# A change to a kernel

A Trainium2 kernel in raw Bass. Each change is traced through the code before it is run; then its result is given, and at the end why.

## The inputs

From the reference program:

~~~python
D_MODEL = 1024
BATCH = 1
SEQ = 256
DEPTH = 2
N_MEM = 256
D_FF = 2816
EPS = 1e-6
GLA_HEADS = 4
GLA_DK = D_MODEL // 2 // GLA_HEADS
GLA_DV = D_MODEL // GLA_HEADS
GLA_GATE_RANK = 16
GLA_GATE_TAU = 16.0
GLA_CHUNK = 64
MLA_HEADS = 8
MLA_Q_RANK = 384
MLA_KV_RANK = 256
MLA_NOPE = 128
MLA_ROPE = 64
MLA_DV = 128
ROPE_BASE = 10000.0
Q_BLOCK = 128
MEM_HEADS = 4
MEM_DH = 128
MEM_Q_WIDTH = MEM_HEADS * MEM_DH
MIX_WIDTH = D_MODEL + MEM_Q_WIDTH
GLA_WIDTHS = (GLA_HEADS * GLA_DK, GLA_HEADS * GLA_DK, GLA_HEADS * GLA_DV,
              GLA_GATE_RANK, GLA_HEADS * GLA_DV, MEM_Q_WIDTH)
GLA_IN = sum(GLA_WIDTHS)
GLA_SPLITS = tuple(int(c) for c in np.cumsum(GLA_WIDTHS)[:-1])
MLA_WIDTHS = (MLA_Q_RANK, MLA_KV_RANK, MLA_ROPE, MEM_Q_WIDTH)
MLA_IN = sum(MLA_WIDTHS)
MLA_SPLITS = tuple(int(c) for c in np.cumsum(MLA_WIDTHS)[:-1])
N_GLA = (DEPTH + 1) // 2
N_MLA = DEPTH // 2
DEPTH_2 = 1
D_MIX = D_MODEL
D_LRU = D_MIX // 2
LRU_HEADS = 8
CONV_WIDTH = 4
LRU_C = 8.0
def setup_inputs(seed=0):
    out = dict(first_inputs(seed))
    for name, value in second_inputs(seed + 1).items():
        if name != "x":
            out[name + "_2"] = value
    return out
def setup_inputs(seed=0):
    import zlib
    import numpy as np
    out = dict(_drawn_inputs(seed))
    spreads = {}
    factors = {'ffn1_norm': 3.083,
     'ffn2_norm': 3.936,
     'mem_norm': 7.709,
     'memq_norm': 8.0,
     'memk_norm': 8.0,
     'gla_out_norm': 4.093,
     'mla_q_norm': 8.0,
     'mla_kv_norm': 8.0,
     'mla_qn_norm': 8.0,
     'mla_qr_norm': 8.0,
     'mla_kn_norm': 8.0,
     'mla_kr_norm': 8.0,
     'norm1_g_2': 4.01,
     'conv_b_2': 3.542,
     'lru_ba_f_2': 29.041,
     'lru_bx_f_2': 27.014,
     'lru_ba_b_2': 33.028,
     'lru_bx_b_2': 21.443,
     'norm2_g_2': 4.974,
     'normf_g_2': 22.856}
    for name, (base, spread) in spreads.items():
        noise = np.random.default_rng([zlib.crc32(name.encode()), seed]).standard_normal(out[name].shape)
        drawn = base * np.exp(spread * noise) if base else spread * noise
        out[name] = __import__('jax').numpy.asarray(drawn.astype(out[name].dtype))
    for name, factor in factors.items():
        out[name] = (out[name] * factor).astype(out[name].dtype)
    return out
~~~

## The kernel

This version passes the check below. Parts that the changes do not touch are left out, as marked.

~~~python
from contextlib import ExitStack
import concourse.bass as bass
from concourse import mybir
import numpy as np
ALU = mybir.AluOpType
ACT = mybir.ActivationFunctionType
AX = mybir.AxisListType
F32 = mybir.dt.float32
F32R = mybir.dt.float32r
BF16 = mybir.dt.bfloat16
I32 = mybir.dt.int32
P = 128
D = 1024
KD = D // P
T = 256
TT = T // P
FF = 2816
EPS = 1e-6
HALF = 512
CW = 256
NCH = FF // CW
N_EVEN, N_ODD = (NCH + 1) // 2, NCH // 2
NFFN = 4
GH, GDK, GDV, GRANK, GC = 4, 128, 256, 16, 64
# ... lines 25 to 34 left out
NE, CAP, FE = 16, 32, 2048
# ... lines 36 to 39 left out
SLOT = 2048
# ... lines 41 to 44 left out
def _pack(names):
    at = 0
# ... lines 47 to 85 left out
def fourier_constants():
# ... lines 87 to 90 left out
    scale = 1.0 / np.sqrt(T * P)
# ... lines 92 to 94 left out
def program(nc, A, out):
    ctx = ExitStack()
    with ctx:
        def sem(name):
            return ctx.enter_context(nc.semaphore(name))
        def place(name, n):
            at = -(-nc.sbuf_base // 32) * 32
            return ctx.enter_context(nc.sbuf_tensor(name, [P, n], F32)), at
        ARENA = 18328
        bulk, bulk_at = place("bulk", 10 * SLOT + ARENA)
        keep, keep_at = place("keep", 52736 - 10 * SLOT - ARENA)
# ... lines 106 to 109 left out
        def words(n):
            at = top[0]
# ... lines 112 to 114 left out
        xT = words(KD * T).rearrange("p (k t) -> p k t", k=KD)
        xn = words(TT * D).rearrange("p (t d) -> p t d", t=TT)
        xnT = words(KD * T).rearrange("p (k t) -> p k t", k=KD)
        ffnbuf = words(4 * 2 * CW)
        gate_sb = ffnbuf[:, 0:4 * CW].rearrange("p (b j t) -> p b j t", b=2, j=2)
        hid = ffnbuf[:, 4 * CW:8 * CW].rearrange("p (b j t) -> p b j t", b=2, j=2)
        memhat = words(KD * T).rearrange("p (k t) -> p k t", k=KD)
        memT = words(KD * T).rearrange("p (k t) -> p k t", k=KD)
# ... lines 123 to 134 left out
        xs = sq.rearrange("p (k t) -> p k t", k=KD)
        up_sb = sq[:, 2 * T:4 * T].rearrange("p (j t) -> p j t", j=2)
        rcol = small[:, 28:30]
        rounded = {}
        def hi(ap):
            n = 1
            for d in ap.shape[1:]:
                n *= d
            at = (bulk_at if ap.tensor.name == bulk.name else keep_at) + 4 * ap.offset
            key = (at, n)
            if key not in rounded:
                rounded[key] = nc.alloc_sbuf_tensor_at(f"part{at}", [P, n], F32R, offset=at)
# ... lines 147 to 152 stand in the diff
            return vec[:, base + i:base + i + 1]
        ps = ctx.enter_context(nc.psum_tensor("ps", [P, 8, HALF], F32))
        def bank(b):
            return ps[:, b, :]
        ybank = ps[:, 4:8, :].rearrange("p (t h) n -> p t h n", t=TT)
        def yT(k):
            return ps[:, 4 + k // 2, (k % 2) * T:(k % 2 + 1) * T]
# ... lines 160 to 190 left out
        gu_used = sem("gu_used")
        dn_used = sem("dn_used")
        gu_hi = sem("gu_hi")
# ... lines 194 to 200 stand in the diff
        hid_hi = sem("hid_hi")
        hid_ready = sem("hid_ready")
        y_done = sem("y_done")
# ... lines 204 to 220 left out
        sum_done = sem("sum_done")
# ... lines 222 to 306 left out
        def out_of(name):
            _, _, eng, n = where[name]
            return (act_out if eng == "act" else dve_out), n
        def tbank(name):
            return bank(where[name][1])
# ... lines 312 to 458 left out
        def mix_slot_free(eng, n):
# ... lines 460 to 466 left out
            L = what[-1]
# ... lines 468 to 483 left out
        for key in mix_slots[:-len(WOUT2)] + LATE + mix_slots[-len(WOUT2):]:
# ... lines 485 to 488 left out
            if what in ("wout0", "wout1"):
                L = int(what[-1])
# ... lines 491 to 531 left out
        def flat(ap):
            return ap.rearrange("p a b -> p (a b)")
        def v3(off, a, b):
# ... lines 535 to 540 stand in the diff
        catT = v3(0, CAT, T)
        catT_hi = v3(3072, CAT, T)
        memH = v3(15376, KD, T)
# ... lines 544 to 549 left out
        pp = memT.rearrange("p k t -> p (k t)").rearrange("p (b t m) -> p b t m", b=4, t=TT)
# ... lines 551 to 554 left out
        alow_w = view(17664, KD * GRANK).rearrange("p (k c) -> p k c", k=KD)
        alow_hi = view(18048, KD * GRANK).rearrange("p (k c) -> p k c", k=KD)
# ... lines 557 to 601 left out
        def after(eng, used, f, c):
            if isinstance(c, int) and c < 2 and f != 2:
                if f:
                    eng.wait_ge(used, NCH * f)
            else:
                eng.wait_ge(used, NCH * f + c - 1)
# ... lines 608 to 617 left out
        def _(sp):
            def w8(w, c0, n):
                return w.rearrange("(k p) n -> p k n", p=P)[:, :, c0:c0 + n]
            def gu_loads(f, c, b):
                L, second = f // 2, f % 2
                wg, wu = [A[f"ffn{second + 1}_w_{n}"][L] for n in ("gate", "up")]
                after(sp, gu_used, f, c)
                if f % 2 and isinstance(c, int) and c == 1:
                    sp.wait_ge(wout_used, (3, CAT // 2 + 3)[f // 2])
                for i, w in enumerate((wg, wu)):
                    src = w.rearrange("(k p) n -> p k n", p=P)[:, :, bass.ds(c * CW, CW)]
                    landing = gate0_loaded if isinstance(c, int) and f == c == i == 0 else gu_ready[b]
                    sp.dma_start(slot(3 * b + i).rearrange("p (k n) -> p k n", k=KD), src).then_inc(landing, 16)
            def dn_load(f, c, b):
                wd = A[f"ffn{f % 2 + 1}_w_down"][f // 2]
                after(sp, dn_used, f, c)
                if f % 2 and isinstance(c, int) and c == 1:
# ... lines 635 to 643 stand in the diff
                    gu_loads(0, 0, p)
                    sp.dma_start(cst[:, P:NCONST], A["const"][:, P:NCONST]).then_inc(const_loaded, 16)
                    sp.dma_start(alow_w, A["vecs"][:, NVA + NVB:NVEC].rearrange("p (k c) -> p k c", k=KD)).then_inc(alow_loaded, 16)
                    gu_loads(0, 1, 1 - p)
                    dn_load(0, 0, p)
# ... lines 649 to 660 stand in the diff
                    what, i = key
                    if what == "none":
                        continue
# ... lines 664 to 666 left out
                    if what.startswith("memkv"):
                        dst, src = s.rearrange("p (k n) -> p k n", k=KD), w8(A["mem_w_kv"][int(what[-1])], i * CW, CW)
                    elif what == "gla":
                        dst, src = s.rearrange("p (k n) -> p k n", k=KD), w8(A["gla_w_in"][0], i, CW)
                    elif what == "mla":
                        dst, src = s.rearrange("p (k n) -> p k n", k=KD)[:, :, 0:i[1]], w8(A["mla_w_in"][0], i[0], i[1])
# ... lines 673 to 675 left out
                    elif what == "uq":
# ... lines 677 to 680 left out
                        for dst, c, width in parts[:-1]:
                            src = w8(A["mla_w_uq"][0], i * 384 + c, width)
                            sp.dma_start(dst, src).then_inc(mix_ready[n % MIX_SLOTS], 16)
                        dst, c, width = parts[-1]
                        src = w8(A["mla_w_uq"][0], i * 384 + c, width)
                    elif what == "ukv":
                        dst = s.rearrange("p (k n) -> p k n", k=2)
                        src = w8(A["mla_w_ukv"][0], i * D, D)
                    elif what == "win2":
                        dst, src = s.rearrange("p (k n) -> p k n", k=KD), w8(A["w_in_2"], i * CW, CW)
                    elif what == "wout2":
                        dst = s.rearrange("p (j n) -> p j n", j=2)
                        src = A["w_out_2"].rearrange("(c j p) n -> c p j n", p=P, j=2)[i]
                    else:
                        dst = s.rearrange("p (j n) -> p j n", j=2)
                        src = A["w_out"][int(what[-1])].rearrange("(c j p) n -> c p j n", p=P, j=2)[i]
                    sp.dma_start(dst, src).then_inc(mix_ready[n % MIX_SLOTS], 16)
# ... lines 698 to 716 left out
            sp.wait_ge(gu_used, NFFN * NCH)
# ... lines 718 to 720 left out
            sp.wait_ge(dn_used, NFFN * NCH)
# ... lines 722 to 748 left out
            for h, landing in ((0, moe_ready[wide_of(47)]), (1, moe_last)):
                dst = wide(wide_of(47)).rearrange("p (b n) -> p b n", b=4)[:, :, h * HALF:(h + 1) * HALF]
                sp.dma_start(dst, w[:, :, h * HALF:(h + 1) * HALF]).then_inc(landing, 16)
# ... lines 752 to 757 left out
        GAINS = [("ffn1", 0), ("mix", 0), ("ffn2", 0), ("ffn1", 8), ("mix", 8), ("ffn2", 8), ("norm1", 0), ("norm2", 0)]
# ... lines 759 to 815 left out
        def _(pe):
# ... lines 817 to 821 left out
            def fed(n, b):
                pe.wait_ge(xnT_dve, 4 * n + b + 1)
            def mean_square(n, to):
                pe.wait_ge(sum_done, n + 1)
                return pe.matmul(to[:, 0:T], mean, sq[:, 0:T], start=True, stop=True)
            def zero_y():
                for b in range(4, 8):
                    pe.matmul(bank(b), zero_bf[0:1, 0:P], zero_bf[0:1, :], start=True, stop=False,
                              skip_group_check=True)
            def ffn(f):
                n, p = (0, 2, 3, 5)[f], PAR[f]
                q = 1 - p
                def terms(b, i, j, k):
# ... lines 835 to 852 stand in the diff
                        if m == 0 and i == 1:
                            pe.wait_ge(gu_hi, 2)
                        if m == 2:
                            pe.wait_ge(gu_split, i + 1)
                        for k in range(KD):
                            if m == i == 0 and k == KD // 2:
                                pe.wait_ge(gu_hi, 1)
                            if m == i == 0 and k % 2 == 0:
                                pe.wait_ge(xnT_act, k // 2 + 1)
                            if m == 1 and i == 0 and k % 2 == 0:
# ... lines 863 to 887 stand in the diff
                    w_l, w_h = [hi(s).rearrange("p (j n) -> p j n", j=2) for s in (slot(3 * b + 2), w_hi(f, b, 2))]
                    for d in range(KD):
                        for j in range(2):
                            wl, wh = [w[:, j, d * P:(d + 1) * P] for w in (w_l, w_h)]
                            h_h, h_l = hi(hid)[:, b, j, :], hi(hid_lo)[:, b, j, :]
                            for m, (w_, h_) in enumerate(((wh, h_h), (wh, h_l), (wl, h_h))):
                                ins = pe.matmul(yT(d), w_, h_, start=(first and d % 2 == j == m == 0),
                                                stop=(last and j == 1 and m == 2), skip_group_check=True)
# ... lines 896 to 899 left out
                def first_mean():
                    pe.wait_ge(const_loaded, 16)
                    mean_square(0, bank(4)).then_inc(rsum_done, 1)
# ... lines 903 to 928 left out
                    ins = pe.matmul(tbank(name)[:, 0:T], w[:, k, c0:c0 + P], src[:, k, :],
                                    start=(k == 0), stop=(k == kn - 1))
                return ins
            def weights(key, k=KD):
                pe.wait_ge(mix_split, split_no[key] + 1)
                return [hi(s).rearrange("p (k n) -> p k n", k=k) for s in (mix_hi_part(key), mslot(key))]
            XNT, MEM = (hi(xnT), hi(xT_lo)), (hi(memH), hi(memT))
            def turned_split(name, w, c0, src):
                y = tbank(name)[:, 0:T]
                for k in range(KD):
                    w_h, w_l = w[0][:, k, c0:c0 + P], w[1][:, k, c0:c0 + P]
                    pe.matmul(y, w_h, src[0][:, k, :], start=(k == 0), stop=False)
                    pe.matmul(y, w_h, src[1][:, k, :], start=False, stop=False)
                    ins = pe.matmul(y, w_l, src[0][:, k, :], start=False, stop=(k == KD - 1))
                return ins
            def rows_split(name, w, src, t):
                y = tbank(name)[:, 0:CW]
                for k in range(KD):
                    x_h, x_l = [part[:, k, t * P:(t + 1) * P] for part in src]
                    pe.matmul(y, x_h, w[0][:, k, :], start=(k == 0), stop=False)
                    pe.matmul(y, x_h, w[1][:, k, :], start=False, stop=False)
# ... lines 950 to 964 left out
            def piece(name):
                _, sq, _, vals, m, _ = pieces[piece_no[name]]
# ... lines 967 to 976 left out
            def head_turn(kind, h):
                tag, n, causal_, _, _, before = kind
# ... lines 979 to 987 left out
            def head_values(kind, values, h):
                tag, n, causal_, _, _, before = kind
                begin(f"{tag}.pv{h}")
                pe.wait_ge(*out_of(f"{tag}.tr{h}"))
                for mt in range(TT):
                    q0 = P if causal_ and mt else 0
                    ins = pe.matmul(tbank(f"{tag}.pv{h}")[:, q0:T], values[:, mt, h * P:(h + 1) * P],
                                    pT[:, h % 2, mt * T + q0:(mt + 1) * T], start=(mt == 0), stop=(mt == 1),
                                    skip_group_check=True)
# ... lines 997 to 1062 left out
            fed(1, 3)
            for w, c0 in (("q", 0), ("k", 512)):
                for h in range(GH):
                    wt = weights(("gla", c0 + (h // 2) * CW))
                    begin(f"{w}{h}")
                    end(turned_split(f"{w}{h}", wt, (h % 2) * P, XNT))
            begin("al")
            pe.wait_ge(alow_split, 1)
            for k in range(KD):
                for m, (w_, x_) in enumerate(((alow_hi, xnT), (alow_hi, xT_lo), (alow_w, xnT))):
                    ins = pe.matmul(tbank("al")[0:GRANK, 0:T], hi(w_)[:, k, :], hi(x_)[:, k, :], start=(k == m == 0),
                                    stop=(k == KD - 1 and m == 2))
            end(ins)
            pe.wait_ge(alpha_loaded, 16)
            pe.wait_ge(*out_of("al"))
            for h in range(GH):
                begin(f"la{h}")
                end(pe.matmul(tbank(f"la{h}")[:, 0:T], alpha_w[0:GRANK, h * GDK:(h + 1) * GDK], al_T[0:GRANK, :],
                              start=True, stop=True))
            for w, c0 in (("v", 1024), ("r", 2064)):
                for s in range(4):
                    wt = weights(("gla", c0 + s * CW))
                    for t in range(TT):
                        begin(f"{w}{s}{t}")
                        end(rows_split(f"{w}{s}{t}", wt, XNT, t))
# ... lines 1088 to 1244 left out
            for k in range(KD):
                if k % 2 == 0:
                    fed(6, k // 2)
                for i in range(CT):
                    w_h, w_l = [part[:, k, (i % 2) * P:(i % 2 + 1) * P] for part in wl[i // 2]]
# ... lines 1250 to 1280 left out
            for i in range(CT):
                begin(f"fb{i}")
                pe.wait_ge(*out_of(f"fa{i}1"))
                for cs in range(2):
                    for t in range(TT):
                        at = 2 * P + (2 * cs + t) * T
# ... lines 1287 to 1291 left out
            def logits(b):
                pe.wait_ge(x_ready, 4 * 7 + b + 1)
                for k in (2 * b, 2 * b + 1):
                    g = k % 4 * CAP
                    pe.matmul(tbank("lo")[g:g + CAP, 0:T], rw[:, k, :], xT[:, k, :], start=(k < 4), stop=False,
                              skip_group_check=True)
# ... lines 1298 to 1346 left out
            for i, (t, m, of) in enumerate(((0, tri, 0), (1, ones, 0), (1, tri, 1))):
                ins = pe.matmul(tbank("cum")[:, t * NE:(t + 1) * NE], m, mask[:, of, :], start=(i == 0), stop=(i != 1),
                                skip_group_check=True)
# ... lines 1350 to 1353 left out
            def gather(e, pieces=range(KD), first=False):
                pe.wait_ge(onehot_ready, e + 1)
                for k in pieces:
                    for t in range(TT):
                        b = bank(2) if first and k >= 2 else bank(1)
                        ins = pe.matmul(b[:, T + k * CAP:T + (k + 1) * CAP], xn[:, t, k * P:(k + 1) * P], S1[:, t, :],
                                        start=(t == 0 and k in (0, 2 if first else 0)), stop=(t == TT - 1),
                                        skip_group_check=True)
# ... lines 1362 to 1365 left out
            def combine(e, h, tiles=range(TT)):
                pe.wait_ge((eo_act, eo_dve)[h], e + 1)
                for t in tiles:
                    ins = pe.matmul(ybank[:, t, h, :], pe_T[:, t, :], eout[:, h, :], start=False, stop=False,
                                    skip_group_check=True)
                    ins.then_inc(y_done if h == 0 or t == 0 else cmb_done, 1)
            def expert(e, n0, q, first=False, third=False):
                def landed_wide(i):
                    n = n0 + i
                    pe.wait_ge(moe_ready[wide_of(n)], 16 * load_turn(n) + (36 // RING * 16 * q if q is not None else 0))
# ... lines 1376 to 1440 left out
            with pe.Fori(0, 5) as q:
                for r in range(3):
                    expert(3 * q + 1 + r, 12 + 12 * r, q, first=(r == 0), third=(r == 2))
        @block.scalar
        def _(act):
# ... lines 1446 to 1450 left out
            def feed(n, late=True):
                gname, g0 = GAINS[n]
                for b in range(4):
                    act.wait_ge(x_ready, 4 * n + b + 1)
                    if late:
                        for k in (2 * b, 2 * b + 1):
                            ins = act.activation(hi(xnT)[:, k, :], xT[:, k, :], ACT.Copy, scale=vcol(gname, g0 + k))
                        ins.then_inc(xnT_act, 1)
                    squares(b)
            def squares(b):
                act.activation(sq[:, b * 2 * T:(b + 1) * 2 * T], flat(xT[:, 2 * b:2 * b + 2, :]),
                               ACT.Square).then_inc(nsq_done, 1)
            def root(of):
                act.activation(rrow, of, ACT.Sqrt, bias=epsc).then_inc(r_root, 1)
            def feed_normed(n):
                gname, g0 = GAINS[n]
                for b in range(4):
                    act.wait_ge(xs_done, 4 * (1, 4).index(n) + b + 1)
                    for k in (2 * b, 2 * b + 1):
                        ins = act.activation(hi(xnT)[:, k, :], xs[:, k, :], ACT.Copy, scale=vcol(gname, g0 + k))
                    ins.then_inc(xnT_act, 1)
            def split_gu(f, c, b):
                gu_landed(act, f, c, b)
                after(act, gu_used, f, c)
                for i in range(2):
                    act.activation(hi(w_hi(f, b, i)), slot(3 * b + i), ACT.Copy).then_inc(gu_hi, 1)
            def split_dn(f, c, b):
                dn_landed(act, f, c, b)
                after(act, dn_used, f, c)
                act.activation(hi(w_hi(f, b, 2)), slot(3 * b + 2), ACT.Copy).then_inc(dn_hi, 1)
            def split_mix(key):
                n = split_no[key]
                mslot_landed(act, key)
                if key in (("memkv0", 2), ("memkv1", 2)):
                    act.wait_ge(dn_used, (NCH, 3 * NCH)[key[0] == "memkv1"] - 1)
                if hi_before[n] is not None:
                    mix_slot_free(act, hi_before[n])
                act.activation(hi(mix_hi_part(key)), mslot(key), ACT.Copy).then_inc(mix_hi, 1)
            def split_ahead(key):
                after_next = SPLIT_AFTER.get(key)
                if after_next is not None:
                    split_mix(after_next)
            def split_cat(L, first, last):
                for s in WOUT[L][first:last]:
                    act.activation(hi(catT_hi)[:, 2 * s:2 * s + 2, :], catT[:, 2 * s:2 * s + 2, :],
                                   ACT.Copy).then_inc(cat_hi, 1)
# ... lines 1497 to 1503 stand in the diff
                    act.activation(small[:, 251:252], epsc, ACT.Sqrt)
                    act.wait_ge(mem_loaded, 16)
                    for t in range(TT):
                        act.activation(memT[:, 4 * t:4 * t + 4, :], mem_rows[:, t, :], ACT.Square,
                                       accum_out=small[:, 18 + t:19 + t]).then_inc(mem_ssq, 1)
                act.wait_ge(rsum_done, f + 1)
                root(bank(4)[:, 0:T])
                if f == 0:
# ... lines 1512 to 1517 stand in the diff
                        for b_ in range(4):
# ... lines 1519 to 1524 stand in the diff
                chunk(1, q)
                with act.Fori(1, N_ODD - 1) as i:
                    chunk(2 * i, p)
                    chunk(2 * i + 1, q)
# ... lines 1529 to 1537 stand in the diff
                if where[name][2] != "act":
                    return
                act.wait_ge(tile_done, done(name))
                src = tbank(name)[:, 0:T] if src is None else src
                act.activation(dst, src, func, **kw).then_inc(act_out, 1)
# ... lines 1543 to 1555 left out
            def piece_squares(name):
                i = piece_no[name]
                _, sq, _, vals, _, _ = pieces[i]
# ... lines 1559 to 1564 left out
            def piece_log(name):
                i = piece_no[name]
                _, _, rs, vals, _, inv = pieces[i]
# ... lines 1568 to 1571 left out
            def piece_root(name):
                _, _, rs, vals, _, _ = pieces[piece_no[name]]
                n = vals[0][0].shape[-1]
                act.wait_ge(*out_of(name))
                act.activation(rs[:, 0:n], rs[:, 0:n], ACT.Exp, scale=-0.5).then_inc(rs_done, 1)
# ... lines 1577 to 1586 left out
            def head_exp(kind, i):
                tag, n, causal_, _, at, before = kind
# ... lines 1589 to 1594 left out
            def head_copy(kind, h):
                tag, n, causal_, _, at, before = kind
                act.wait_ge(tile_done, done(f"{tag}.tr{h}"))
                bk = tbank(f"{tag}.tr{h}")
                if causal_:
                    act.activation(pT[:, h % 2, 0:T], bk[:, 0:T], ACT.Copy)
                    act.activation(pT[:, h % 2, 3 * P:4 * P], bk[:, 3 * P:4 * P], ACT.Copy).then_inc(act_out, 1)
                else:
                    act.activation(pT[:, h % 2, :], bk, ACT.Copy).then_inc(act_out, 1)
# ... lines 1604 to 1618 left out
            act.activation(small[0:1, 250:251], zero_bf[0:1, 0:1], ACT.Copy)
            act.wait_ge(vec_loaded, 16)
            gname, g0 = GAINS[0]
            for b in range(4):
                if b == 3:
                    act.wait_ge(gate0_loaded, 16)
                    act.activation(hi(w_hi(0, 0, 0))[:, SLOT // 2:SLOT], slot(0)[:, SLOT // 2:SLOT], ACT.Copy).then_inc(gu_hi, 1)
                act.wait_ge(x_ready, b + 1)
                for k in (2 * b, 2 * b + 1):
                    ins = act.activation(hi(xnT)[:, k, :], xT[:, k, :], ACT.Copy, scale=vcol(gname, g0 + k))
                ins.then_inc(xnT_act, 1)
            gu_landed(act, 0, 0, 0)
            act.activation(hi(w_hi(0, 0, 1)), slot(1), ACT.Copy).then_inc(gu_hi, 1)
            for b in range(4):
                squares(b)
            ffn(0)
            feed(1, late=False)
            act.wait_ge(alow_loaded, 16)
            act.activation(hi(alow_hi), alow_w, ACT.Copy).then_inc(alow_high, 1)
            act.dma_start(alpha_w[0:GRANK, :], A["gla_w_alpha"][0]).then_inc(alpha_loaded, 16)
            act.dma_start(gout, A["gla_out_norm"][0].partition_broadcast(P)).then_inc(gout_loaded, 16)
            mem_kv(0, 1)
            for w, c0, dst in (("q", 0, q_T), ("k", 512, k_T)):
# ... lines 1642 to 1654 left out
            act.activation(small[:, 20:28], lam8, ACT.Exp, scale=-1.0).then_inc(lam_exp, 1)
# ... lines 1656 to 1658 left out
            act.activation(qi, bcum, ACT.Exp, scale=1.0 / TAU).then_inc(g_exp, 1)
            act.activation(qe, gt1, ACT.Exp, scale=1.0 / TAU).then_inc(g_exp, 1)
            act.activation(ke, gt1, ACT.Exp, scale=-1.0 / TAU).then_inc(g_exp, 1)
            act.wait_ge(g_diff, 3)
            act.activation(kdec, kdec, ACT.Exp, scale=1.0 / TAU).then_inc(g_exp, 1)
# ... lines 1664 to 1693 left out
            def gla_root():
                act.wait_ge(go_ssq, TT * GH)
                act.activation(small[:, 32:40], small[:, 32:40], ACT.Sqrt, bias=epsc, scale=1.0 / GDV).then_inc(go_ssq, 1)
# ... lines 1697 to 1821 left out
            def lru_root(dr):
                b_ = lru_bufs(dr)[3]
                act.wait_ge(l_m2, dr + 1)
                act.activation(b_, b_, ACT.Sqrt, scale=-1.0).then_inc(l_root, 1)
# ... lines 1826 to 1836 left out
            for h in range(2):
                act.wait_ge(lru_full, h + 1)
                act.activation(hi(mixH)[:, 2 * h:2 * h + 2, :], lru_bufs(0)[0][:, 2 * h:2 * h + 2, :], ACT.Copy).then_inc(lru_high, 1)
# ... lines 1840 to 1847 left out
            for i in range(4):
                by_k = xn[:, i // 2, :].rearrange("t (k c) -> t k c", k=KD)[:, :, (i % 2) * P // 2:(i % 2 + 1) * P // 2]
                evac(f"xr{i}", by_k, tbank(f"xr{i}").rearrange("t (c k) -> t k c", k=KD),
                     scale=rcol[:, i // 2:i // 2 + 1])
            def expert(e, first):
                act.wait_ge(moe_used, 12 * e + 4)
                act.activation(esilu, bank(0), ACT.Silu).then_inc(es_done, 1)
                act.wait_ge(tr_done, 2 * e + 1)
                act.activation(ehT, bank(0), ACT.Copy).then_inc(hT_ready, 1)
# ... lines 1857 to 1859 left out
                act.activation(eout[:, 0, :], bank(2), ACT.Copy).then_inc(eo_act, 1)
# ... lines 1861 to 1864 left out
            for n, (h, t) in enumerate((h, t) for h in range(2) for t in range(TT)):
# ... lines 1866 to 1868 left out
                if h:
# ... lines 1870 to 1872 left out
                    act.activation(ssq, ssq, ACT.Sqrt, bias=small[:, 16 + t:17 + t], scale=1.0 / D).then_inc(root_done, 1)
            for t in range(TT):
                act.wait_ge(z_done, t + 1)
                act.wait_ge(r_done, NFFN + 3 + t)
                act.activation(xn[:, t, 0:HALF], xn[:, t, 0:HALF], ACT.Copy, scale=small[:, 18 + t:19 + t]).then_inc(out_act, 1)
        @block.vector
        def _(dve):
# ... lines 1880 to 1882 left out
                ins.then_inc(dve_chain, 1)
                dve.wait_ge(dve_chain, chain[0])
            def low(n, b, of):
                gname, g0 = GAINS[n]
                dve.wait_ge(xnT_act, 4 * n + b + 1)
                for k in (2 * b, 2 * b + 1):
                    ins = dve.scalar_tensor_tensor(out=hi(xT_lo)[:, k, :], in0=of[:, k, :], scalar=vcol(gname, g0 + k),
                                                   in1=as32(xnT)[:, k, :], op0=ALU.mult, op1=ALU.subtract)
                ins.then_inc(xnT_dve, 1)
            def take(n, b, factor):
                xs_, y_ = xT[:, 2 * b:2 * b + 2, :], ps[:, 4 + b, :].rearrange("p (k t) -> p k t", k=2)
                if n == 0:
                    dve.wait_ge(x_turned, b + 1)
                    dve.tensor_copy(xs_, y_).then_inc(x_ready, 1)
                else:
                    dve.wait_ge(*y_waits(n)[b])
                    dve.scalar_tensor_tensor(out=xs_, in0=y_, scalar=factor, in1=xs_, op0=ALU.mult,
                                             op1=ALU.add).then_inc(x_ready, 1)
# ... lines 1901 to 1917 left out
            def split_gu(f, c, b):
                for i in range(2):
                    dve.wait_ge(gu_hi, (c + NCH * f) * 2 + i + 1)
                    dve.tensor_tensor(hi(slot(3 * b + i)), slot(3 * b + i), as32(w_hi(f, b, i)), ALU.subtract).then_inc(gu_split, 1)
            def split_dn(f, c, b):
                dve.wait_ge(dn_hi, c + NCH * f + 1)
                dve.tensor_tensor(hi(slot(3 * b + 2)), slot(3 * b + 2), as32(w_hi(f, b, 2)), ALU.subtract).then_inc(dn_split, 1)
            def split_mix(key):
                dve.wait_ge(mix_hi, split_no[key] + 1)
                dve.tensor_tensor(hi(mslot(key)), mslot(key), as32(mix_hi_part(key)), ALU.subtract).then_inc(mix_split, 1)
# ... lines 1928 to 1931 left out
            def split_cat(L, first, last):
                for n in range(first, last):
# ... lines 1934 to 1936 left out
                    dve.tensor_tensor(hi(catT)[:, 2 * s:2 * s + 2, :], c, as32(catT_hi)[:, 2 * s:2 * s + 2, :],
                                      ALU.subtract).then_inc(cat_split, 1)
            def lambdas():
# ... lines 1940 to 1945 left out
                link(dve.tensor_scalar(pl, s2, 1.0 / 17, 1.0 / 15, ALU.mult, ALU.add))
                for n in (13, 11, 9, 7, 5, 3, 1):
                    link(dve.tensor_tensor(pl, pl, s2, ALU.mult))
                    link(dve.tensor_scalar(pl, pl, 1.0 / n, None, ALU.add))
                link(dve.tensor_tensor(pl, pl, s_, ALU.mult))
                link(dve.tensor_scalar(pl, pl, -2.0, None, ALU.mult))
                link(dve.scalar_tensor_tensor(out=pl, in0=vec[:, NVA + 16:NVA + 24], scalar=0.0, in1=pl, op0=ALU.min,
                                              op1=ALU.add))
                dve.tensor_scalar(lam8, pl, LRU_C, None, ALU.mult).then_inc(lam_done, 1)
# ... lines 1955 to 1961 stand in the diff
                    mem_rows_normed()
# ... lines 1963 to 1972 stand in the diff
                    dve.wait_ge(hid_full, c + NCH * f + 1)
                    dve.tensor_copy(hi(hid)[:, b], gate_sb[:, b]).then_inc(hid_hi, 1)
                    dve.wait_ge(hid_hi, c + NCH * f + 1)
                    dve.tensor_tensor(hi(hid_lo)[:, b], gate_sb[:, b], as32(hid)[:, b], ALU.subtract).then_inc(hid_ready, 1)
                    if isinstance(c, int) and f == c == 0:
                        for b_ in range(4):
# ... lines 1979 to 1984 stand in the diff
                chunk(1, q)
                if f == 3:
                    lambdas()
                with dve.Fori(1, N_ODD - 1) as i:
                    chunk(2 * i, p)
                    chunk(2 * i + 1, q)
# ... lines 1991 to 1999 stand in the diff
                dve.wait_ge(mem_ssq, 3)
                link(dve.reciprocal(small[:, 18:20], small[:, 18:20]))
# ... lines 2002 to 2004 left out
            def evac(name, dst, src=None):
# ... lines 2006 to 2008 left out
                dve.tensor_copy(dst, tbank(name)[:, 0:T] if src is None else src).then_inc(dve_out, 1)
# ... lines 2010 to 2020 left out
            def norm_pieces(names):
                for name in names:
                    i = piece_no[name]
                    _, _, rs, vals, _, _ = pieces[i]
# ... lines 2025 to 2029 left out
            def head_max(kind, i):
                tag, n, causal_, cat0, at, before = kind
                bk = tbank(f"{tag}.sc{i}")
                dve.wait_ge(tile_done, done(f"{tag}.sc{i}"))
                if causal_:
# ... lines 2035 to 2037 left out
                    dve.tensor_reduce(stat(at, i, 0)[:, 1:2], bk[:, T:2 * T], AX.X, ALU.max, negate=True).then_inc(mx_done, 1)
# ... lines 2039 to 2041 left out
            def head_norm(kind, h):
                tag, n, causal_, cat0, at, before = kind
# ... lines 2044 to 2066 left out
            dve.tensor_copy(hi(w_hi(0, 0, 0))[:, 0:SLOT // 2], slot(0)[:, 0:SLOT // 2]).then_inc(gate0_half, 1)
# ... lines 2068 to 2076 left out
            dve.tensor_tensor(hi(alow_w), alow_w, as32(alow_hi), ALU.subtract).then_inc(alow_split, 1)
# ... lines 2078 to 2085 left out
            for h in range(GH):
                name = f"la{h}"
                if where[name][2] == "dve":
                    dve.wait_ge(tile_done, done(name))
                    dve.tensor_scalar(gt1[:, h, :], tbank(name)[:, 0:T], vcol("gla_b", h), None,
                                      ALU.add).then_inc(dve_out, 1)
# ... lines 2092 to 2098 left out
            dve.tensor_tensor(f1.rearrange("p (c s) -> p c s", s=GC), cv,
                              cv[:, :, GC // 2 - 1:GC // 2].broadcast_to([P, GH * T // GC, GC]),
                              ALU.subtract).then_inc(g_diff, 2)
            dve.tensor_tensor(flat(kdec).rearrange("p (c s) -> p c s", s=GC),
                              cv[:, :, GC - 1:GC].broadcast_to([P, GH * T // GC, GC]), cv,
                              ALU.subtract).then_inc(g_diff, 1)
# ... lines 2105 to 2110 left out
            scale = float(GDK) ** -0.5
# ... lines 2112 to 2137 left out
            def states(n):
                for hp in range(2):
                    name = f"u{n}{hp}"
                    dve.wait_ge(tile_done, done(name))
                    if n == 0:
                        dve.wait_ge(dn_used, NCH)
# ... lines 2144 to 2207 left out
            def squares(name):
                i = piece_no[name]
                _, sq_, _, vals, _, _ = pieces[i]
# ... lines 2211 to 2389 left out
            both = tbank("ls")[:, 0:TT * (NE + 1)].rearrange("p (t e) -> p t e", t=TT)
# ... lines 2391 to 2401 left out
            w_, src = work[0:NE, :], tbank("aft")[0:NE, 0:T]
# ... lines 2403 to 2474 left out
        def _(pool):
# ... lines 2476 to 2602 left out
~~~

## The check

Each version is built for the chip and then run in the instruction-level simulator with its race detector on. The run must end, and the outputs must be finite and agree with the reference within bounds. A version can fail by a data race, a semaphore race, a deadlock, NaN or inf, wrong values, a read of memory that it has not written, or a refusal by the build. The simulator fills memory that was never written with NaN and refuses most reads of bytes that still belong to an earlier tile. The race detector takes semaphore waits and drains, with what follows from them, as order. Queue order serves between TensorE's matmuls and transposes, except in the row-tile case below; on another engine it does not order a compute instruction's write after an earlier compute instruction's read, whatever the distance. It also counts as data races, when nothing orders them, two engines on one PSUM bank and 32-partition quadrant, reads included; two matmuls from different row tiles of one tiling mode into one bank and quadrant; and two Pool instructions in which different Q7 cores both read or both write the same 16 partitions, the cores being counted from each operand's start partition. A wait on an engine's compute instruction covers its earlier compute instructions. Most reads of SBUF or PSUM bytes last written under another tensor's name are refused, padding included.

## Change 1, to the kernel above

~~~diff
--- before.py
+++ after.py
@@ -147,6 +147,12 @@
             return bass.AP(rounded[key], 0, [[n, P]] + [list(d) for d in ap.ap[1:]])
         def as32(ap):
             return hi(ap).bitcast(F32)
+        def pair(first, second):
+            at, to = [(bulk_at if ap.tensor.name == bulk.name else keep_at) + 4 * ap.offset for ap in (first, second)]
+            k, n = first.shape[1:]
+            low, size = min(at, to), abs(to - at) // 4 + k * n
+            both = nc.alloc_sbuf_tensor_at(f"pair{low}_{size}", [P, size], F32R, offset=low)
+            return bass.AP(both, (at - low) // 4, [[size, P], [n, k], [(to - at) // 4, 2], [1, n]])
         zero_bf = ctx.enter_context(nc.sbuf_tensor("zero_bf", [1, HALF], BF16))
         def vcol(name, i=0):
             base = VROW[name] + (NVA if name in ("ba_f", "bx_f", "lam_f", "ba_b", "bx_b", "lam_b") else 0)
@@ -194,7 +200,11 @@
         dn_hi = sem("dn_hi")
         gu_split = sem("gu_split")
         dn_split = sem("dn_split")
+        gate_full = sem("gate_full")
+        low_out = sem("low_out")
+        gate_free = sem("gate_free")
         ga_done = sem("ga_done")
+        up_done = sem("up_done")
         gu_free = sem("gu_free")
         gate_done = sem("gate_done")
         hid_full = sem("hid_full")
@@ -535,6 +545,7 @@
             return view(off, a * b).rearrange("p (a b) -> p a b", a=a)
         xT_lo = v3(6160, KD, T)
         hid_lo = view(8208, 4 * CW).rearrange("p (b j t) -> p b j t", b=2, j=2)
+        x_pair = pair(xnT, xT_lo)
         PAR = (0, 0, 1, 1)
         def w_hi(f, b, i):
             return view((9232, 0)[1 - b if f == 3 else b] + i * SLOT, SLOT)
@@ -635,9 +646,6 @@
                     sp.wait_ge(wout_used, (CAT // 2, CAT)[f // 2])
                 src = wd.rearrange("(j p) n -> p j n", p=P)[:, bass.ds(c * 2, 2), :]
                 sp.dma_start(slot(3 * b + 2).rearrange("p (j n) -> p j n", j=2), src).then_inc(dn_ready[b], 16)
-            def ffn_chunk(f, c, b):
-                gu_loads(f, c, b)
-                dn_load(f, c, b)
             def ffn_loads(f):
                 p = PAR[f]
                 if f == 0:
@@ -649,12 +657,23 @@
                     sp.dma_start(mem_rows, A["mem"][0].rearrange("(t p) d -> p t d", p=P)).then_inc(mem_loaded, 16)
                     dn_load(0, 1, 1 - p)
                 else:
-                    ffn_chunk(f, 0, p)
-                    ffn_chunk(f, 1, 1 - p)
+                    if f != 2:
+                        gu_loads(f, 0, p)
+                        dn_load(f, 0, p)
+                        gu_loads(f, 1, 1 - p)
+                    else:
+                        gu_loads(f, 1, 1 - p)
+                        dn_load(f, 0, p)
+                    dn_load(f, 1, 1 - p)
+                gu_loads(f, 2, p)
                 with sp.Fori(1, N_ODD) as i:
-                    ffn_chunk(f, 2 * i, p)
-                    ffn_chunk(f, 2 * i + 1, 1 - p)
-                ffn_chunk(f, NCH - 1, p)
+                    gu_loads(f, 2 * i + 1, 1 - p)
+                    dn_load(f, 2 * i, p)
+                    gu_loads(f, 2 * i + 2, p)
+                    dn_load(f, 2 * i + 1, 1 - p)
+                if f == 1:
+                    gu_loads(2, 0, PAR[2])
+                dn_load(f, NCH - 1, p)
             def mix_loads(n0, n1):
                 for n in range(n0, n1):
                     key = mix_slots[n]
@@ -835,18 +854,28 @@
                     w_l, w_h = [hi(s).rearrange("p (k n) -> p k n", k=KD) for s in (slot(3 * b + i), w_hi(f, b, i))]
                     w_l, w_h = [w[:, k, j * P:(j + 1) * P] for w in (w_l, w_h)]
                     return (w_h, hi(xnT)[:, k, :]), (w_h, hi(xT_lo)[:, k, :]), (w_l, hi(xnT)[:, k, :])
+                def product(b, i, j, k):
+                    (w_h, _), _, (w_l, x_h) = terms(b, i, j, k)
+                    y = bank(2 * i + j)
+                    pe.matmul(y, w_h, x_pair[:, k], start=(k == 0), stop=False, skip_group_check=True)
+                    return pe.matmul(y[:, T:2 * T], w_l, x_h, start=False, stop=(k == KD - 1), skip_group_check=True)
                 def gate_up_first(b):
                     if f:
                         pe.wait_ge(gu_split, NCH * f * 2 + 2)
-                    for k in range(KD if f else 0):
+                    for k in range(KD - 2 if f else 0):
                         if k % 2 == 0:
                             fed(n, k // 2)
-                        for j in range(2):
-                            for i in range(2):
-                                y = ps[:, 2 * b + j, i * T:(i + 1) * T]
-                                for m, (w_, x_) in enumerate(terms(b, i, j, k)):
-                                    ins = pe.matmul(y, w_, x_, start=(k == i == m == 0), stop=(k == KD - 1 and m == 2),
-                                                    skip_group_check=True)
+                        for i in range(2):
+                            for j in range(2):
+                                product(b, i, j, k)
+                    if f:
+                        fed(n, KD // 2 - 1)
+                        for i in range(2):
+                            for j in range(2):
+                                for k in (KD - 2, KD - 1):
+                                    ins = product(b, i, j, k)
+                            if i == 0:
+                                ins.then_inc(gate_full, 1)
                     for m, i in () if f else ((0, 0), (1, 0), (0, 1), (1, 1), (2, 0), (2, 1)):
                         if m == i == 0:
                             pe.wait_ge(gate0_half, 1)
@@ -863,25 +892,23 @@
                                 fed(n, k // 2)
                             for j in range(2):
                                 w_, x_ = terms(b, i, j, k)[m]
-                                ins = pe.matmul(ps[:, 2 * b + j, i * T:(i + 1) * T], w_, x_, start=(k == i == m == 0),
-                                                stop=(k == KD - 1 and m == 2), skip_group_check=True)
+                                ins = pe.matmul(bank(2 * i + j)[:, min(m, 1) * T:(min(m, 1) + 1) * T], w_, x_,
+                                                start=(k == m == 0), stop=(k == KD - 1 and m == 2), skip_group_check=True)
+                        if m == 2 and i == 0:
+                            ins.then_inc(gate_full, 1)
                     ins.then_inc(gu_used, 1)
                     if f:
                         mean_square(n, bank(4)).then_inc(rsum_done, 1)
                 def gate_up(c, b, between=None):
-                    if not (isinstance(c, int) and c < 2):
-                        pe.wait_ge(gu_free, NCH * f + c - 1)
-                    for j in range(2):
-                        for i in range(2):
-                            if j == 0:
-                                pe.wait_ge(gu_split, (c + NCH * f) * 2 + i + 1)
-                            y = ps[:, 2 * b + j, i * T:(i + 1) * T]
+                    for i in range(2):
+                        pe.wait_ge((gate_free, gu_free)[i], NCH * f + c)
+                        pe.wait_ge(gu_split, (c + NCH * f) * 2 + i + 1)
+                        for j in range(2):
                             for k in range(KD):
-                                for m, (w_, x_) in enumerate(terms(b, i, j, k)):
-                                    ins = pe.matmul(y, w_, x_, start=(k == m == 0), stop=(k == KD - 1 and m == 2))
-                            if between is not None and i == 0:
-                                between[j]()
-                    ins.then_inc(gu_used, 1)
+                                ins = product(b, i, j, k)
+                            if between is not None and j == 0:
+                                between[i]()
+                        ins.then_inc((gate_full, gu_used)[i], 1)
                 def down(c, b, first=False, last=False):
                     pe.wait_ge(dn_split, c + NCH * f + 1)
                     pe.wait_ge(hid_ready, c + NCH * f + 1)
@@ -1497,7 +1524,20 @@
             def ffn(f):
                 p = PAR[f]
                 q = 1 - p
+                def low_half(c, i, dst):
+                    act.wait_ge((gate_full, gu_used)[i], c + NCH * f + 1)
+                    act.activation(dst, ps[:, 2 * i:2 * i + 2, T:2 * T], ACT.Copy).then_inc(low_out, 1)
+                def low_halves(c, b):
+                    if not (isinstance(c, int) and f == 0 and c < 2):
+                        act.wait_ge(hid_ready, c + NCH * f - 1)
+                    low_half(c, 0, gate_sb[:, b])
+                    if not (isinstance(c, int) and f == c == 0):
+                        act.wait_ge(hid_full, c + NCH * f)
+                    if isinstance(c, int) and c == 0:
+                        act.wait_ge(sum_done, (0, 2, 3, 5)[f] + 1)
+                    low_half(c, 1, up_sb)
                 split_gu(f, 1, q)
+                low_halves(0, p)
                 split_dn(f, 0, p)
                 if f == 0:
                     act.wait_ge(const_loaded, 16)
@@ -1512,6 +1552,8 @@
                     act.wait_ge(mem_ssq, 2)
                     act.activation(small[:, 18:20], small[:, 18:20], ACT.Sqrt, bias=epsc, scale=1.0 / D).then_inc(mem_ssq, 1)
                 def chunk(c, b, gu=True, dn=True):
+                    if not (isinstance(c, int) and c == 0):
+                        low_halves(c, b)
                     act.wait_ge(ga_done, c + NCH * f + 1)
                     act.activation(gate_sb[:, b], gate_sb[:, b], ACT.Silu).then_inc(gate_done, 1)
                     if isinstance(c, int) and f == c == 0:
@@ -1519,6 +1561,8 @@
                             evac(f"mh{b_}", memhat[:, 2 * b_:2 * b_ + 2, :], tbank(f"mh{b_}"))
                     if gu:
                         split_gu(f, c + 2, b)
+                    elif f == 1 and dn:
+                        split_gu(2, 0, b)
                     if dn:
                         split_dn(f, c + 1, 1 - b)
                 chunk(0, p)
@@ -1529,9 +1573,7 @@
                 chunk(NCH - 3, p)
                 chunk(NCH - 2, q, gu=False)
                 chunk(NCH - 1, p, gu=False, dn=False)
-                if f == 1:
-                    split_gu(2, 0, q)
-                else:
+                if f != 1:
                     for i in range(2):
                         split_mix((("memkv0", None, "memkv1", "win2")[f], i))
             def evac(name, dst, src=None, func=ACT.Copy, **kw):
@@ -1955,7 +1997,15 @@
             def ffn(f):
                 n, p = (0, 2, 3, 5)[f], PAR[f]
                 q = 1 - p
+                def gate_sum(c, b):
+                    dve.wait_ge(low_out, 2 * (c + NCH * f) + 1)
+                    dve.tensor_tensor(gate_sb[:, b], ps[:, 0:2, 0:T], gate_sb[:, b], ALU.add).then_inc(gate_free, 1)
+                def up_sum(c):
+                    dve.wait_ge(low_out, 2 * (c + NCH * f) + 2)
+                    dve.tensor_tensor(up_sb, ps[:, 2:4, 0:T], up_sb, ALU.add).then_inc(gu_free, 1)
                 split_gu(f, 1, q)
+                gate_sum(0, p)
+                up_sum(0)
                 split_dn(f, 0, p)
                 inverse(n).then_inc(r_done, 1)
                 if f == 0:
@@ -1963,10 +2013,16 @@
                 dve.wait_ge(r_done, f + 1)
                 def chunk(c, b, gu=True, dn=True):
                     r2 = rrow.unsqueeze(1).broadcast_to([P, 2, T])
-                    dve.wait_ge(gu_used, c + NCH * f + 1)
-                    dve.tensor_tensor(gate_sb[:, b], ps[:, 2 * b:2 * b + 2, 0:T], r2, ALU.mult).then_inc(ga_done, 1)
-                    dve.tensor_tensor(up_sb, ps[:, 2 * b:2 * b + 2, T:2 * T], r2, ALU.mult).then_inc(gu_free, 1)
+                    begun = isinstance(c, int) and c == 0
+                    if not begun:
+                        gate_sum(c, b)
+                    dve.wait_ge(gate_free, c + NCH * f + 1)
+                    dve.tensor_tensor(gate_sb[:, b], gate_sb[:, b], r2, ALU.mult).then_inc(ga_done, 1)
+                    if not begun:
+                        up_sum(c)
                     dve.wait_ge(gu_free, c + NCH * f + 1)
+                    dve.tensor_tensor(up_sb, up_sb, r2, ALU.mult).then_inc(up_done, 1)
+                    dve.wait_ge(up_done, c + NCH * f + 1)
                     dve.wait_ge(gate_done, c + NCH * f + 1)
                     dve.tensor_tensor(gate_sb[:, b], gate_sb[:, b], up_sb, ALU.mult).then_inc(hid_full, 1)
                     after(dve, dn_used, f, c)
@@ -1979,6 +2035,8 @@
                             evac(f"mh{b_}", memhat[:, 2 * b_:2 * b_ + 2, :], tbank(f"mh{b_}"))
                     if gu:
                         split_gu(f, c + 2, b)
+                    elif f == 1 and dn:
+                        split_gu(2, 0, b)
                     if dn:
                         split_dn(f, c + 1, 1 - b)
                 chunk(0, p)
@@ -1991,9 +2049,7 @@
                 chunk(NCH - 3, p)
                 chunk(NCH - 2, q, gu=False)
                 chunk(NCH - 1, p, gu=False, dn=False)
-                if f == 1:
-                    split_gu(2, 0, q)
-                else:
+                if f != 1:
                     for i in range(2):
                         split_mix((("memkv0", None, "memkv1", "win2")[f], i))
             def mem_rows_normed():
~~~

### Trace

1. Hunks in order:
- `pair(first, second)` allocates an F32R tensor `pair{low}_{size}` at the lower address and returns an AP of dims [P], [k], [2], [n].
- New semaphores: `gate_full`, `low_out`, `gate_free`, `up_done`.
- `x_pair = pair(xnT, xT_lo)`.
- SP: `ffn_chunk` goes. Gate/up and down loads are interleaved, and `gu_loads(2, 0, PAR[2])` moves into f=1.
- PE: `product` writes one 512-column matmul plus a 256-column one. Gate now uses banks 0 and 1, up uses banks 2 and 3, with columns T:2T for the low products.
- ACT: `low_half` copies columns T:2T to `gate_sb[:, b]` or `up_sb`. `split_gu(2, 0, b)` moves into chunk 9 of f=1.
- DVE: `gate_sum` and `up_sum` add columns 0:T to the copies. The multiplications by `r2` now run in place in SBUF.

2. PSUM reuse. Does PE overwrite banks still being read? `pe.wait_ge((gate_free, gu_free)[i], NCH * f + c)`: for f=0, c=1 the value is 1, reached by `gate_sum(0, p)`. For c=2 it is 2, from chunk 1. For c=10 of f=1 it is 21, from chunk 9. Each sum waits on `low_out`, so both readers of the old chunk are covered. The removed wait `gu_free >= NCH*f + c - 1` matched two bank pairs by parity, and the stricter value matches the single pair now used.

3. ACT and DVE on one bank. ACT reads banks 0,1 after `gate_full >= c + NCH*f + 1`. DVE reads them after `low_out >= 2*(c + NCH*f) + 1`. ACT issues gate then up, each adding 1, so chunk 0 gives 1 and 2, and chunk 10 of f=0 gives 21 and 22. While DVE reads banks 0,1, ACT may read banks 2,3 and PE may write those only after `gu_free`. There is no shared bank.

4. Accumulation bits. In `product`, k=0 starts with a full-bank matmul, clearing and setting all 512 columns; the second, `start=False`, adds onto T:2T. In the first f=0 chunk, m=0 starts on columns 0:T, and m=1 lands on T:2T whose bits were cleared, so it overwrites. m=2 then adds. The sum of halves equals the old three-term sum.

5. SBUF reuse. Does ACT overwrite `gate_sb[:, b]` too early? Chunk c waits `hid_ready >= c + NCH*f - 1`, so chunk c-2 has finished its low split. For f=2, c=0 that is 21, the ninth chunk of f=1, whose buffer is 1 = `PAR[2]`. `up_sb` waits `hid_full >= c + NCH*f`, the last reader. At c=0 the `sum_done` wait covers `sq`, which `up_sb` aliases. The exemption of f=c=0 is closed by that same wait.

6. DVE in-place chain. `gate_sum` increments `gate_free` and the multiply waits `c + NCH*f + 1`; `up_sum` increments `gu_free` and is waited; the `up_sb` multiply increments `up_done` and is waited before the product. Silu waits `ga_done`. All are ordered. Each sum has one PSUM and one SBUF input, which is legal.

7. Load order and deadlock. `gu_loads(2,0,1)` waits `gu_used >= 22 - 1 = 21`, met when chunk 9 of f=1 has finished its gate/up. That chunk used buffer 1, so the slot is free. SP then issues the last `dn_load(1,10,0)`. Chunk 9 of gate/up needs loads up to `gu 9` and down loads up to 8, already issued. ACT at chunk 9 with `dn` true runs `split_gu(2,0,1)` before `split_dn(1,10,0)`; the loads come in that order. `gu_loads(2,1,0)` waits 22, chunk 10. DVE mirrors ACT. No cycle is visible. Lines 903 to 928, which call `gate_up` and `down`, are left out.

8. The new name. Who writes the bytes that `x_pair[:, k]` reads? The reads are in `pe.matmul(y, w_h, x_pair[:, k], ...)`, through the tensor `pair{low}_{size}`. The high half is written by `act.activation(hi(xnT)[:, k, :], ...)`, whose name is `part{at}` from `hi`. The low half is written by `dve.scalar_tensor_tensor(out=hi(xT_lo)[:, k, :], ...)`, another `part{at}`. No printed instruction writes through `x_pair` or through any AP on that tensor.

9. Is the address alone enough, since the bytes are right and are finished (`fed` waits `xnT_dve`, which follows `xnT_act`)? The check refuses most reads of bytes last written under another tensor's name. The passing code keeps to this. `as32` reads `hi(ap).bitcast(F32)` rather than the plain F32 view: the split subtracts `as32(w_hi(f, b, i))`, not `w_hi(f, b, i)`, and `low` subtracts `as32(xnT)`, not `xnT`. The matmuls read `hi(xnT)` and `hi(xT_lo)`, the written names. `x_pair` is the printed access that departs from it, and no line copies or rewrites those bytes under the pair name.

10. When is it met? `gate_up_first(b)` with f=0 uses `terms`, with the old names, so chunk 0 is clean. The first `product` comes from `gate_up` at chunk 1 of f=0, certain on every schedule and before any output.

11. Operand legality. The moving operand is [P, 2, 256], partition step one row of `both`, 512 columns, one bank of output: within the limits. The pair step depends on the placements of `words` and `view`, whose bodies are left out, so its 16-bit range is not decided here. Whether the builder takes a [P,2,256] operand against a [P,512] output, the Trainium skill does not say.

12. Weighing. The semaphore counts, bank ownership and load order close in steps 2 to 7. What stays open is the read of the two halves under the pair tensor's name, written only under two `part` names. It is certain at the second chunk's first matmul. The forecast is a refused read, with some doubt about how strictly overlapping names are tracked.

Verdict before the run: it reads memory that it has not written, or goes out of bounds (chance of passing: 34 in 100).

### Result

The version read memory that it had not written, or went out of bounds.

~~~text
RuntimeError: Attempt to read data for sbuf tensor pair123072_18312_49 (id: 9) accessed memory that's potentially conflicting with
  - part188128_801 (line 146, 
~~~

## Trying a fix

Steps 8 to 10 found this fault. `pair123072` starts at `xT_lo`; 18312 words less 8 * 256 leave 16264, and 123072 + 4 * 16264 = 188128 is the `xnT` half. Line 146, `hi`'s allocation, made `part188128`; the message is cut after that. Writers and readers need one name.

~~~diff
--- before.py
+++ after.py
@@ -144,6 +144,7 @@
             key = (at, n)
             if key not in rounded:
-                rounded[key] = nc.alloc_sbuf_tensor_at(f"part{at}", [P, n], F32R, offset=at)
-            return bass.AP(rounded[key], 0, [[n, P]] + [list(d) for d in ap.ap[1:]])
+                rounded[key] = (nc.alloc_sbuf_tensor_at(f"part{at}", [P, n], F32R, offset=at), 0, n)
+            whole, start, row = rounded[key]
+            return bass.AP(whole, start, [[row, P]] + [list(d) for d in ap.ap[1:]])
         def as32(ap):
             return hi(ap).bitcast(F32)
@@ -153,4 +154,6 @@
             low, size = min(at, to), abs(to - at) // 4 + k * n
             both = nc.alloc_sbuf_tensor_at(f"pair{low}_{size}", [P, size], F32R, offset=low)
+            for o in (at, to):
+                rounded[(o, k * n)] = (both, (o - low) // 4, size)
             return bass.AP(both, (at - low) // 4, [[size, P], [n, k], [(to - at) // 4, 2], [1, n]])
         zero_bf = ctx.enter_context(nc.sbuf_tensor("zero_bf", [1, HALF], BF16))
~~~

From the call of `pair` on, `hi` and `as32` of `xnT` and `xT_lo` reach the same bytes through the pair tensor, so writes and the wide read share one name. Addresses, counts and space stay. The risks are a read judged by its span over the words between the halves, an earlier left-out call of `hi` that kept a `part` name, and a later fault over banks 0 to 3 in left-out code. Passing is somewhat likelier than not. Chance of passing: 62 in 100.

The patched version passed the check.

The run confirms that one name for both halves ends the refusal. It showed no second fault, nor any harm from the wide read; the patched version was not run on a chip. The program does the same as before, and only the check is quiet: addresses, instructions and waits are unchanged. Nothing of the change is given up. That `pair123072` "starts at `xT_lo`" rests on left-out placements. No other printed line calls `pair`.

## Why change 1 failed

The rule that decides is the check's: most reads of bytes last written under another tensor's name are refused. Before the change `hi` kept to it by itself, since `rounded` handed every writer and reader of one address and size the same tensor; `pair` allocated outside it.

Only the checker objects, as far as the code shows: `fed` orders the read after the writes, and the Trainium skill's SBUF page describes an operand as a start address with steps and counts, so a name does not reach the machine.

The trace in hindsight. Steps 8 and 9 decided it. In step 5 the "ninth chunk" is chunk 9, the tenth. Step 10's place, the first `product` at chunk 1 of f=0, rests on the left-out calls to `gate_up`; the message names no instruction. Step 11's doubts are settled as far as build and simulator go: the patched version keeps `product`, so the [P, 2, 256] operand against a 512-column output is accepted, and so is the step of 16264 elements between the halves, whichever its sign. Step 12's doubt on how strictly names are tracked is settled by the refusal. The load order of step 7 and the semaphore counts of steps 2 to 6 stand in the patched version too, and it passed.

To carry over. When a change adds a second tensor over bytes that already have a name, list each writer and reader of those bytes and check that every read uses the name last written, even if address and waits are right.
